# A change to a kernel

A Trainium2 kernel in raw Bass. Each change is traced through the code before it is run; then its result is given, and at the end why.

## The inputs

From the reference program:

~~~python
D_MODEL = 1024
BATCH = 1
SEQ = 256
DEPTH = 2
N_MEM = 256
HEAD_DIM = 64
ROT_DIM = HEAD_DIM // 4
ROPE_THETA = 500000.0
EPS = 1e-6
NEG_INF = -1e30
N_MIXERS = 3
A_HEADS = D_MODEL // HEAD_DIM
A_WIDTH = A_HEADS * HEAD_DIM
A_PATTERNS = ((128, 1), (512, 4), (2048, 16))
A_BLOCK = 64
B_HEADS = D_MODEL // (2 * HEAD_DIM)
B_WIDTH = B_HEADS * 2 * HEAD_DIM
B_QBLOCK = 128
C_HEADS = D_MODEL // HEAD_DIM
C_KV_HEADS = max(1, C_HEADS // 8)
C_GROUP = C_HEADS // C_KV_HEADS
C_Q_WIDTH = C_HEADS * HEAD_DIM
C_KV_WIDTH = C_KV_HEADS * HEAD_DIM
C_RADIUS = 128
C_BLOCK = 128
X_HEADS = 4
X_HEAD_DIM = D_MODEL // X_HEADS
_FF_RAW = -(-8 * D_MODEL // 3)
D_FF = -(-_FF_RAW // 256) * 256
N_A = len(range(0, DEPTH, N_MIXERS))
N_B = len(range(1, DEPTH, N_MIXERS))
N_C = len(range(2, DEPTH, N_MIXERS))
N_META = 16
DN_HEADS = 4
DN_DK = 128
DN_DV = 128
DN_KEY = DN_HEADS * DN_DK
DN_VAL = DN_HEADS * DN_DV
CONV_W = 4
CHUNK = 64
SA_HEADS = 8
SA_DH = 64
SA_W = SA_HEADS * SA_DH
def setup_inputs(seed=0):
    out = dict(first_inputs(seed))
    for name, value in second_inputs(seed + 1).items():
        if name != "x":
            out[name + "_2"] = value
    return out
def setup_inputs(seed=0):
    import zlib
    import numpy as np
    out = dict(_drawn_inputs(seed))
    spreads = {}
    factors = {'b_lam_q1': 5.668, 'dn_norm_g_2': 6.242, 'b_grp_2': 8.0, 'b_rtr_2': 4.083}
    for name, (base, spread) in spreads.items():
        noise = np.random.default_rng([zlib.crc32(name.encode()), seed]).standard_normal(out[name].shape)
        drawn = base * np.exp(spread * noise) if base else spread * noise
        out[name] = __import__('jax').numpy.asarray(drawn.astype(out[name].dtype))
    for name, factor in factors.items():
        out[name] = (out[name] * factor).astype(out[name].dtype)
    return out
~~~

## The kernel

This version passes the check below. Parts that the changes do not touch are left out, as marked.

~~~python
import math
from contextlib import ExitStack
import numpy as np
import concourse.bass as bass
from concourse import mybir
F32 = mybir.dt.float32
I32 = mybir.dt.int32
F32R = mybir.dt.float32r
U32 = mybir.dt.uint32
BF16 = mybir.dt.bfloat16
ALU = mybir.AluOpType
ACT = mybir.ActivationFunctionType
# ... lines 13 to 16 left out
S1 = 256
# ... lines 18 to 45 left out
TABLES2 = dict(triu=128, cos2=272, sin2=272, causal=816, decay=128, strict=128,
               levels=7 * 128, iota=32, group=32, edges=9, count=MAX_STEPS,
# ... lines 48 to 54 left out
def tables():
# ... lines 56 to 72 left out
    count = sum(((abs(q - k) % d == 0) & (abs(q - k) // d <= w // (2 * d))).astype(np.float64)
                for w, d in PATTERNS)
    m = np.where(count > 0, np.log(np.maximum(count, 1)) * math.sqrt(HD), NEG).astype(np.float32)
# ... lines 76 to 82 left out
    for n, (t0, c, _) in enumerate(QUERY):
# ... lines 84 to 91 left out
    two["count"][:] = np.arange(MAX_STEPS)
# ... lines 93 to 100 left out
def build(nc, A, out):
    ctx = ExitStack()
    with ctx:
# ... lines 104 to 120 left out
        def held(n):
            return acts[:, n * KT * S2:(n + 1) * KT * S2].rearrange("p (k t) -> p k t", k=KT)
        uT, oT, sq, hT = (held(n) for n in range(4))
        tab1 = sb("tables1", [P, W1])
        ones = sb("ones", [P, P])
# ... lines 126 to 151 left out
        ident = tab1[:, O1["ident"][0]:O1["ident"][0] + P]
        rot1 = tab1[:, O1["rot1"][0]:O1["rot1"][0] + P]
        rot2 = tab1[:, O1["rot2"][0]:O1["rot2"][0] + P]
        invf = tab1[:, O1["invf"][0]:O1["invf"][0] + 1]
        maskA = tab1[:, O1["maskA"][0]:O1["maskA"][0] + 2 * S1]
# ... lines 157 to 176 left out
        ps = ctx.enter_context(nc.psum_tensor("ps", [P, BANKS, BANK_W], F32))
# ... lines 178 to 264 left out
        count, slot_of, token = T2("count"), T2("slot_of"), T2("token")
# ... lines 266 to 419 left out
        use = [0] * BANKS
# ... lines 421 to 451 left out
        def parts(kind, g):
            per = 4 if kind == "A" else 2
            names = [("qk", g), ("qk", 4 + g), ("v", g)] if g < 4 else [("mk", c) for c in range(3)]
            m = per * (g - 1)
            return names, ([(what, m + i) for i in range(per)] for what in "STVNHQ")
        def mixer_order(kind):
            if kind == "A":
                order = [("qk", 0, 0), ("qk", 0, 1), ("memT",), ("qk", 4, 0), ("qk", 4, 1), ("norm",), ("mem",), ("v", 0, 0), ("rot", 0), ("rtok",),
                         ("v", 0, 1), ("rot", 4)]
            else:
                order = [("qk", 0, 0), ("qk", 0, 1), ("norm",), ("qk", 4, 0), ("rot", 0), ("qk", 4, 1), ("v", 0, 0), ("rtok",), ("rot", 4), ("v", 0, 1)]
# ... lines 463 to 473 left out
        def mixer_scalar_order(kind):
            order = [("qk", 0), ("split", "qk", 0), ("norm",)] if kind == "A" else [("norm",), ("qk", 0), ("split", "qk", 0)]
            order += [("qk", 4), ("split", "qk", 4), ("v", 0)]
# ... lines 477 to 528 left out
        for l in range(DEPTH):
# ... lines 530 to 532 left out
            n0 = 1 + 6 * l
            wkv = A["x_wkv"][l]
            for what, *at in mixer_order(kind):
                if what == "norm":
                    take("norm", n0)
# ... lines 538 to 541 left out
                elif what == "mem":
                    take("norm", 0)
# ... lines 544 to 554 left out
                elif at[1] == 0:
                    g = at[0]
                    take(what, l, g)
                    src = dict(qk=(w_in, 0), v=(w_in, 2048), mk=(wkv, 0))[what]
                    bay_chunk((what, l, g), cols(src[0], src[1] + 256 * g, src[1] + 256 * g + 256), (what, l, g))
            for g in range(4):
                take("o", l, g)
                if g == 1:
                    take("norm", n0 + 1)
                bay_chunk(("o", l, g), cols(w_out, 256 * g, 256 * g + 256), ("o", l, g))
            for c in range(4):
                if c == 3:
                    take("norm", n0 + 2)
# ... lines 568 to 586 left out
            take("norm", n0 + 3)
            gu = A["w_gate_up"][l]
            for c in range(11):
                take("g", l, c)
                take("u", l, c)
                if c == 0:
                    take("norm", n0 + 4)
# ... lines 594 to 596 left out
            for g in range(4):
                take("d", l, g)
                if g == 1:
                    take("norm", n0 + 5)
# ... lines 601 to 611 left out
        take("metaT")
# ... lines 613 to 621 left out
        UP, ROWS, Y0 = 0, (1, 2), 3
        def up_use(s, l, nth):
            return s * 3 + (3 * l + 3 + nth)
        def row_use(s, l, nth):
            return s * 2 + (l + 1 + nth)
# ... lines 627 to 645 left out
        for l in range(DEPTH):
            w2in = A["w_in_2"][l]
            take("sm", l)
# ... lines 649 to 707 left out
            take("mu", l, 0)
            take("va", l, 0)
            take("rt", l)
# ... lines 711 to 713 left out
            take("rk", l)
            loop_entry[l] = list(use)
            chunk_order.append(("experts", l, None))
            for s_ in range(SLOTS):
                last_tile[s_] = ("mu", l, 1)
            take("mu", l, 1)
            take("va", l, 1)
# ... lines 721 to 725 left out
        def _(sp):
            sp.dma_start(tab1[:, :], A["tables1"]).then_inc(x_in, 16)
# ... lines 728 to 733 left out
            for n, (k, src, _) in enumerate(bay_order):
# ... lines 735 to 758 left out
            for slot, parts, last, *more in chunk_order:
# ... lines 760 to 769 left out
                if slot == "experts":
# ... lines 771 to 777 left out
                    for g in range(8):
                        for m in ((0, 1, 4, 5, 6, 7, 2, 3, 8, 9, 10, 11) if g == 0 else range(12)):
# ... lines 780 to 806 left out
                            elif g0 >= 0 and m0 == 8:
                                end = sp.value_load(steps[0:1, l, g0 + 1:g0 + 2], min_val=1, max_val=1000)
                                sp.wait_ge(loop_full[ROWS[1]], row_use(end, l, 0))
                            expert_load(g, m)
                    if l == 0:
                        b, u = tiles[("rt", 0)]
# ... lines 813 to 826 left out
        def _(pe):
            def begin(*key):
                b, u = tiles[key]
                if u > 1:
                    pe.wait_ge(free[b], u - 1)
                return b
# ... lines 833 to 851 left out
            def project(key, src, halves=(0, 1)):
                w = split_weights(*key)
                b = begin(*key) if 0 in halves else tiles[key][0]
# ... lines 855 to 863 left out
            def project_values(key, halves=(0, 1)):
                w = split_weights(*key)
                b = begin(*key) if 0 in halves else tiles[key][0]
# ... lines 867 to 875 left out
            def project_rows(l, m):
                key = ("xo_rows", l, m)
                w = split_weights(*key)
                if m == 0:
                    for c in range(4):
                        begin("xo", l, c)
# ... lines 882 to 895 left out
            def project_tok(key, slot, src, t0, tn):
                b = begin(*key)
# ... lines 898 to 901 left out
            def sum_squares(n, sem_, base, groups, width):
                b = begin("norm", n)
                for k in range(KT):
                    if k % (KT // groups) == 0:
                        pe.wait_ge(sem_, base + k // (KT // groups) + 1)
                    last = nc.tensor.matmul(ps[:, b, 0:width], ones[:, :], sq[:, k, 0:width],
                                            start=(k == 0), stop=(k == KT - 1))
                last.then_inc(full[b], 1)
            def sum_branch(n, base, g, eps_row=False):
                b = begin("norm", n) if g == 0 else tiles[("norm", n)][0]
                if eps_row and g == 0:
                    nc.tensor.matmul(ps[:, b, 0:S1], ones[0:1, :], eps_u[0:1, :], start=True, stop=False)
                pe.wait_ge(post_sq, base + g + 1)
                for k in (2 * g, 2 * g + 1):
                    last = nc.tensor.matmul(ps[:, b, 0:S1], ones[:, :], sq[:, k, 0:S1],
                                            start=(k == 0 and not eps_row), stop=(k == KT - 1))
                if g == 3:
                    last.then_inc(full[b], 1)
            def attention(l, kind, what, m):
                base_s = {"A": 0, "B": 20, "X": 16 if l == 0 else 28}[kind]
                if what == "S":
                    for c in range(score_tiles(kind)):
                        b = begin("S", l, kind, m, c)
                        for j in range(2):
                            o = ps[:, b, j * S1:(j + 1) * S1]
                            if kind == "X":
                                for a in range(2):
                                    last = nc.tensor.matmul(o, qT[:, 2 * m + a, j * P:(j + 1) * P],
                                                            kT[:, 2 * m + a, :], start=(a == 0), stop=(a == 1))
                            else:
                                ft, p0 = (m // 2, HD * (m % 2)) if kind == "A" else (m, HD * c)
                                last = nc.tensor.matmul(o, qT[p0:p0 + HD, ft, j * P:(j + 1) * P],
                                                        kT[p0:p0 + HD, ft, :], start=True, stop=True)
                        last.then_inc(full[b], 1)
                elif what == "T":
                    pe.wait_ge(p_ready, base_s + m + 1)
                    b = begin("T", l, kind, m)
                    s, c = place(kind, m)
                    for j in range(2):
                        for kt in range(2):
                            last = nc.tensor.transpose(ps[:, b, kt * S1 + j * P:kt * S1 + (j + 1) * P],
                                                       probs[:, s, c, j * S1 + kt * P:j * S1 + (kt + 1) * P],
                                                       ident)
                    last.then_inc(full[b], 1)
                else:
                    pe.wait_ge(pt_ready, base_s + m + 1)
                    pT = probsT[:, m % 2, :]
                    if kind == "A":
                        p0 = HD * (m % 2)
                        b = begin("V", l, kind, m) if m % 2 == 0 else tiles[("V", l, kind, m - 1)][0]
                        for kt in range(2):
                            last = nc.tensor.matmul(ps[p0:p0 + HD, b, 0:S1], vt[:, kt, HD * m:HD * m + HD],
                                                    pT[:, kt * S1:(kt + 1) * S1], start=(kt == 0), stop=(kt == 1))
                        if m % 2:
                            last.then_inc(full[b], 1)
                    else:
                        b = begin("V", l, kind, m)
                        nv = 1 if kind == "B" else 2
                        for nt in range(nv):
                            for kt in range(2):
                                v0 = P * (nv * m + nt)
                                last = nc.tensor.matmul(ps[:, b, nt * S1:(nt + 1) * S1], vt[:, kt, v0:v0 + P],
                                                        pT[:, kt * S1:(kt + 1) * S1], start=(kt == 0), stop=(kt == 1))
                        last.then_inc(full[b], 1)
            def turn_rows(name, src):
                for c in range(4):
                    b = begin(name, c)
                    for a in range(2):
                        for t in range(2):
# ... lines 971 to 982 stand in the diff
                return r12(oH[:, k, :]), r12(oT[:, k, 0:S1])
            for l in range(DEPTH):
                kind = "AB"[l]
                n0 = 1 + 6 * l
                p0 = 1 + 3 * l
                def u_tiles(p, of):
                    seen = set()
                    def src(k):
                        if k % 2 == 0 and k not in seen:
                            seen.add(k)
                            pe.wait_ge(u_ready, 4 * p + k // 2 + 1)
                        return of(k)
                    return src
                def memory_u(k):
                    if k % 2 == 0:
                        pe.wait_ge(mem_u, 4 * l + k // 2 + 1)
                    return u_of(k)
                src = u_tiles(p0 - 1, u_of)
                per = 4 if kind == "A" else 2
                turned_at = [g for what, *at in mixer_order(kind) if what == "qk" and at[1] == 1 for g in at[:1]]
                for what, *at in mixer_order(kind):
                    if what == "qk":
                        project(("qk", l, at[0]), src, at[1:])
                    elif what == "v":
                        project_values(("v", l, at[0]), at[1:])
                    elif what == "mk":
                        project(("mk", l, at[0]), memory_u if at == [0, 0] else u_of, at[1:])
                    elif what == "norm":
                        sum_squares(n0, pre_sq, 2 * (p0 - 1), 2, S1)
                    elif what == "memT":
                        pe.wait_ge(mem_in, 16 * 13)
                        turn_rows("memT", memin)
                        b = begin("gT2")
                        for n in range(DEPTH):
                            last = nc.tensor.transpose(ps[:, b, 81 * n:81 * n + 81], grows[0:81, 1 + n, :], ident[0:81, 0:81])
                        last.then_inc(full[b], 1)
                    elif what == "mem":
                        pe.wait_ge(mem_sq, 1)
                        b = begin("norm", 0)
                        for k in range(KT):
                            last = nc.tensor.matmul(ps[:, b, 0:S1], ones[:, :], yT[:, k, 0:S1], start=(k == 0), stop=(k == KT - 1))
                        last.then_inc(full[b], 1)
                    elif what == "rot":
                        g = at[0]
                        pe.wait_ge(q_raw, 8 * l + turned_at.index(g) + 1)
                        b = begin("rot", l, g)
                        qk = (qT if g < 4 else kT)[:, 2 * (g % 4):2 * (g % 4) + 2, :].rearrange("p a t -> p (a t)")
                        nc.tensor.matmul(ps[:, b, :], rot1, qk, start=True, stop=True).then_inc(full[b], 1)
                    elif what == "rtok":
                        pe.wait_ge(late_ready, p0)
                        b = begin("rtok", l)
                        for t in range(2):
                            last = nc.tensor.transpose(ps[:, b, t * P:(t + 1) * P], rstd_u[:, t * P:(t + 1) * P], ident)
                        last.then_inc(full[b], 1)
                    elif what == "ss":
                        pe.wait_ge(sub_sq, 8)
                        b = begin("ss")
                        for h in range(KT):
                            last = nc.tensor.matmul(ps[0:KT, b, 0:S1], head_of[:, 7 - h:15 - h], sq[:, h, 0:S1],
                                                    start=(h == 0), stop=(h == KT - 1))
                        last.then_inc(full[b], 1)
                    elif what == "sub":
                        pe.wait_ge(sub_root, 1)
                        for c in range(4):
                            b = begin("sub", c)
                            for a in range(2):
                                last = nc.tensor.matmul(ps[:, b, a * S1:(a + 1) * S1], ident[0:KT, 2 * c + a:2 * c + a + 1].broadcast_to([KT, P]),
                                                        rstd[0:KT, 0:S1], start=True, stop=True)
                            last.then_inc(full[b], 1)
                    else:
                        m = at[0]
                        if what == "S" and m % per == 0:
                            pe.wait_ge(qk_ready, 8 * l + 2 * (m // per + 1))
                        if what == "V" and m % per == 0:
                            pe.wait_ge(v_ready, 8 * l + m // per + 1)
                        attention(l, kind, what, m)
                if kind == "B":
                    pe.wait_ge(sub_done, 4)
                else:
                    pe.wait_ge(o_ready, 8)
                for g in range(4):
                    project(("o", l, g), o_src)
                    if g:
# ... lines 1066 to 1071 stand in the diff
                        sum_branch(n0 + 1, 12 * l, 3)
                src = u_tiles(p0, o_src)
                pe.wait_ge(xqk_raw, 4 * l + 4)
                for what, m in memory_order():
                    if what == "xq":
                        project(("xq", l, m), src)
                    elif what == "xo":
                        pe.wait_ge(o_ready, O_DONE[(l, "X")] - 3 + m)
                        project_rows(l, m)
                    else:
                        if what == "S":
                            pe.wait_ge(xq_ready, 4 * l + m + 1)
                        if what == "V" and m == 0:
                            pe.wait_ge(v_ready, 8 * l + 8)
                        attention(l, "X", what, m)
# ... lines 1087 to 1092 stand in the diff
                    project(("u", l, c), src)
                    if c == 0:
                        sum_squares(n0 + 4, pre_sq, 2 * (p0 + 1), 2, S1)
                pe.wait_ge(late_ready, p0 + 2)
                for g in range(4):
                    b = begin("d", l, g)
                    for a in range(3):
                        w = split_weights("d", l, g, a)
                        for nt in range(2):
                            for k in range(8 * a, min(8 * a + 8, FT)):
                                if g == 0 and nt == 0 and k % 2 == 0:
                                    pe.wait_ge(hid_ready, 11 * l + k // 2 + 1)
                                if nt == 0:
                                    rest_of(("d", l, g, a), k - 8 * a)
                                at = (k - 8 * a) * 256 + nt * P
                                last = split_products(ps[:, b, nt * S1:(nt + 1) * S1], [x[:, at:at + P] for x in w],
                                                      (r12(hidH(k)[:, 0, :]), r12(hid[:, k, :])),
                                                      start=(k == 0 and nt == 0), stop=(k == FT - 1 and nt == 1))
                        last.then_inc(full[b] if a == 2 else full[BANKS], 1)
# ... lines 1112 to 1117 stand in the diff
            for k in range(KT):
                last = nc.tensor.transpose(ps[:, b, 16 * k:16 * k + 16], meta_rows[:, k * P:(k + 1) * P], ident[0:16, 0:16])
            last.then_inc(full[b], 1)
            def project2(key, slot, at, step, dst_n=S2):
                b = begin(*key)
                for k in range(KT):
                    last = nc.tensor.matmul(ps[:, b, 0:S2], ring[:, slot, at + k * step:at + k * step + P], hT[:, k, :],
                                            start=(k == 0), stop=(k == KT - 1))
                last.then_inc(full[b], 1)
            def each_head(key, fn):
                b = begin(*key)
                for h in range(DH):
                    last = fn(b, h)
                last.then_inc(full[b], 1)
            def sum_features(key, src, arrived, base, each=4):
                b = begin(*key)
                for k in range(KT):
                    if k % each == 0:
                        pe.wait_ge(arrived, base + k // each + 1)
                    last = nc.tensor.matmul(ps[:, b, 0:S2], ones[:, :], src[:, k, :], start=(k == 0), stop=(k == KT - 1))
                last.then_inc(full[b], 1)
            for l in range(DEPTH):
                if l == 0:
                    pe.wait_ge(h_ready, 24)
                    pe.wait_ge(meta_ready, 1)
                else:
                    pe.wait_ge(ln_done, 2)
                pe.wait_ge(small_in, 48 * (l + 1))
                b = begin("sm", l)
                for n, (t0, L) in enumerate(TOK):
                    for k in range(KT):
                        last = nc.tensor.matmul(ps[0:L, b, 16 * n:16 * n + 16], hT[:, k, t0:t0 + L], small_w[:, k, 128:144],
                                                start=(k == 0), stop=(k == KT - 1))
                for k in range(KT):
                    last = nc.tensor.matmul(ps[0:32, b, 48:64], hT[:, k, 240:272], small_w[:, k, 128:144], start=(k == 0), stop=(k == KT - 1))
                last.then_inc(full[b], 1)
                def rotated(which):
                    for what, nm, i, j in rot_tiles(which):
                        if what == "proj":
                            if nm == "ik":
                                b = begin("proj", l, nm, i)
                                for k in range(KT):
                                    last = nc.tensor.matmul(ps[:, b, 0:S2], small_w[:, k, 0:P], hT[:, k, :], start=(k == 0), stop=(k == KT - 1))
                                last.then_inc(full[b], 1)
                            else:
                                project2(("proj", l, nm, i), weights(nm, l), i * P, 512)
                        else:
                            pe.wait_ge(raw2, 13 * l + j + 1)
                            b = begin("rot2", l, nm, i)
                            nc.tensor.matmul(ps[:, b, 0:S2], rot2, dict(sq=qs, sk=ks, iq=iq, ik=ik)[nm][:, i, :],
                                             start=True, stop=True).then_inc(full[b], 1)
                rotated(INDEX)
                pe.wait_ge(rot_done, 13 * l + 5)
                for n, (t0, L, W) in enumerate(QUERY):
                    for h in range(SH):
                        p0 = HD * (h % 2)
                        b = begin("ix", l, n, h)
# ... lines 1175 to 1180 left out
                for i in range(8):
                    pe.wait_ge(l2_sq, 8 * l + i + 1)
                    b = begin("l2", l, i)
                    nc.tensor.matmul(ps[:, b, 0:S2], ones[:, :], sq[:, i, :], start=True, stop=True).then_inc(full[b], 1)
# ... lines 1185 to 1188 left out
                def scores_of(g):
                    n, odd, c0, H = GROUPS[g]
                    t0, L, W = QUERY[n]
                    b = begin("aS", l, g)
# ... lines 1193 to 1198 left out
                def turn_probs(g):
                    n, odd, c0, H = GROUPS[g]
                    pe.wait_ge(exp2, 8 * l + g + 1)
                    b = begin("aT", l, g)
# ... lines 1203 to 1207 left out
                def values_of(g):
                    n, odd, c0, H = GROUPS[g]
                    pe.wait_ge(pt2, 8 * l + g + 1)
                    b = begin("aV", l, g)
# ... lines 1212 to 1223 left out
                def turn_out(n):
                    pe.wait_ge(o_tok_ready, 8 * l + (2, 6, 8)[n])
                    b = begin("aO", l, n)
# ... lines 1227 to 1239 left out
                b = begin("gcc", l)
# ... lines 1241 to 1274 left out
                    if lv:
                        for n in live:
                            L = TOK[n][1]
                            pe.wait_ge(x_sb, xn[(lv, n)])
                            each_head(("Y", l, lv, n), lambda b, h: nc.tensor.matmul(
                                ps[0:L, b, h * P:h * P + L], TT[0:L, n, h * P:h * P + L], Xs[0:L, n, h * P:h * P + L], start=True, stop=True))
                            each_head(("Z", l, lv, n), lambda b, h: nc.tensor.matmul(
                                ps[0:L, b, h * P:h * P + L], Xs[0:L, n, h * P:h * P + L], TT[0:L, n, h * P:h * P + L], start=True, stop=True))
                    side_work(f"lv{lv}")
                pe.wait_ge(t_ready, sum(LV) * (l + 1))
                for n, (t0, L) in enumerate(TOK):
                    pe.wait_ge(kbe_ready, 3 * l + n + 1)
                    each_head(("W", l, n), lambda b, h: nc.tensor.matmul(
                        ps[:, b, h * P:h * P + L], k_be[0:L, n, h * P:(h + 1) * P], TT[0:L, n, h * P:h * P + L], start=True, stop=True))
                side_work("w")
                pe.wait_ge(tokens_ready, l + 1)
                for n, (t0, L) in enumerate(TOK):
                    if n:
                        pe.wait_ge(w_ready, 3 * l + n + 1)
                        pe.wait_ge(state_ready, 2 * l + n)
                    def new_values(b, h):
                        o = ps[0:L, b, h * P:(h + 1) * P]
                        last = nc.tensor.matmul(o, TT[0:L, n, h * P:h * P + L], v_beta[0:L, n, h * P:(h + 1) * P], start=True, stop=(n == 0))
                        if n:
                            last = nc.tensor.matmul(o, w_T[:, n, h * P:h * P + L], state[:, h * P:(h + 1) * P], start=False, stop=True)
                        return last
                    each_head(("vn", l, n), new_values)
                    side_work(f"vn{n}")
                    pe.wait_ge(vn_ready, 3 * l + n + 1)
                    def outputs(b, h):
                        o = ps[:, b, h * P:h * P + L]
                        if n:
                            nc.tensor.matmul(o, state[:, h * P:(h + 1) * P], cv_qk[:, h, t0:t0 + L], start=True, stop=False)
                        return nc.tensor.matmul(o, v_new[0:L, h * P:(h + 1) * P], QK[0:L, n, h * P:h * P + L], start=(n == 0), stop=True)
                    each_head(("od", l, n), outputs)
                    if n < 2:
                        each_head(("su", l, n), lambda b, h: nc.tensor.matmul(
                            ps[:, b, h * P:(h + 1) * P], k_tok[0:L, n, h * P:(h + 1) * P], v_new[0:L, h * P:(h + 1) * P], start=True, stop=True))
                        side_work(f"su{n}")
                side_work("od2")
                pe.wait_ge(on_sq, l + 1)
                for h in range(DH):
                    b = begin("on", l, h)
                    nc.tensor.matmul(ps[:, b, 0:S2], ones[:, :], sq[:, h, :], start=True, stop=True).then_inc(full[b], 1)
                side_work("on")
                pe.wait_ge(sa_ready, 3 * l + 3)
                wo_slots = [weights("wo", l, c) for c in range(2)]
                wo_banks = []
                def out_products(i, ks_):
                    b, s = wo_banks[i], wo_slots[i // 4]
                    for k in ks_:
                        at = k * 512 + (i % 4) * P
                        last = nc.tensor.matmul(ps[:, b, 0:S2], ring[:, s, at:at + P], oT[:, k, :], start=(k == 4), stop=(k == 3))
                    return last
                for i in range(KT):
                    wo_banks.append(begin("wo", l, i))
                    out_products(i, range(4, KT))
                pe.wait_ge(dn_done, 4 * l + 4)
# ... lines 1333 to 1339 stand in the diff
                for n, (t0, L) in enumerate(TOK):
                    for k in range(KT):
                        last = nc.tensor.matmul(ps[0:L, b, 36 * n:36 * n + 36], hT[:, k, t0:t0 + L], router_w[:, k, :],
                                                start=(k == 0), stop=(k == KT - 1))
                last.then_inc(full[b], 1)
                for n, (t0, L) in enumerate(TOK):
                    for c in range(2):
                        b = begin("ht", l, n, c)
# ... lines 1348 to 1353 stand in the diff
                    for a1 in range(a + 1):
                        last = nc.tensor.matmul(ps[0:La, b, a * NE:(a + 1) * NE], (strict if a1 == a else ones)[0:TOK[a1][1], 0:La],
                                                chosen[0:TOK[a1][1], a1, :], start=(a1 == 0), stop=(a1 == a))
                for a, (_, La) in enumerate(TOK):
                    last = nc.tensor.matmul(ps[:, b, 3 * NE:4 * NE], ones[0:La, :], chosen[0:La, a, :], start=(a == 0), stop=(a == 2))
                last.then_inc(full[b], 1)
                for b in range(BANKS):
                    pe.wait_ge(free[b], loop_entry[l][b])
                start = 0 if l == 0 else pe.value_load(steps[0:1, 0, 8:9], min_val=1, max_val=MAX_STEPS // 2)
                def begin_l(b, before):
                    pe.wait_ge(loop_free[b], before + 1)
                    return b
                def slots(s, before):
                    b = begin_l(UP, before)
                    for n, (t0, L) in enumerate(TOK):
                        last = nc.tensor.matmul(ps[:, b, 0:5], sel[0:L, n, :], slot_cols[0:L, n, 0:5], start=(n == 0), stop=(n == 2))
                    last.then_inc(loop_full[b], 1)
                def turn_rows(a, before):
                    b = begin_l(ROWS[a], before)
                    for k in range(4):
                        last = nc.tensor.transpose(ps[:, b, k * P:(k + 1) * P], x_rows[:, (4 * a + k) * P:(4 * a + k + 1) * P], ident)
                    last.then_inc(loop_full[b], 1)
                pe.wait_ge(sel_ready, start + (3 * l + 1))
                for b in range(Y0, BANKS):
                    last = nc.tensor.matmul(ps[:, b, :], zeros_b[:, 0:P], zeros_b[:, :], start=True, stop=False)
# ... lines 1379 to 1384 stand in the diff
                for a in range(2):
                    turn_rows(a, row_use(start, l, -1))
                pe.wait_ge(steps_ready, l + 1)
                def expert_step(s, g):
                    b = begin_l(UP, up_use(s, l, 0))
                    for k in range(KT):
                        if k % 4 == 0:
                            pe.wait_ge(xg_ready, s * 2 + (2 * l + k // 4 + 1))
                        for j in range(4):
                            last = nc.tensor.matmul(ps[32 * j:32 * j + 32, b, :].rearrange("p (a n) -> p a n", a=2),
                                                    x_g[:, k, 32 * j:32 * j + 32],
                                                    expert_weights(g, 2 * j, 2).rearrange("p (a k n) -> p k a n", a=2, k=KT)[:, k],
                                                    start=(k == 0), stop=(k == KT - 1))
                    last.then_inc(loop_full[b], 1)
                    pe.wait_ge(rows_in, s * 16 + 16 * (l + 2))
                    turn_rows(0, row_use(s, l, 0))
                    pe.wait_ge(ehid_ready, s + 1)
                    b = begin_l(UP, up_use(s, l, 1))
                    for f in range(2):
                        last = nc.tensor.transpose(ps[:, b, f * P:(f + 1) * P], e_hid[:, f * P:(f + 1) * P], ident)
                    last.then_inc(loop_full[b], 1)
                    turn_rows(1, row_use(s, l, 0))
                    for m in (8, 10):
                        pe.wait_ge(expert_in[pair_of(g, m)], expert_count(l, g, m))
                    pe.wait_ge(ehidT_ready, s + 1)
                    for a in range(2):
                        b = begin_l(ROWS[a], row_use(s, l, 1))
                        for f in range(2):
                            for j in range(4):
                                at = f * DM + a * 512
                                last = nc.tensor.matmul(ps[32 * j:32 * j + 32, b, :], e_hidT[:, f, 32 * j:32 * j + 32],
                                                        expert_weights(g, 8 + j)[:, at:at + 512], start=(f == 0), stop=(f == 1))
                        last.then_inc(loop_full[b], 1)
                    def add_out(i0):
                        for i, t0, t1, b, at in Y_PIECES:
                            if i0 <= i < i0 + 4:
                                nc.tensor.matmul(ps[:, b, at:at + t1 - t0], r12(e_out[:, i * P:(i + 1) * P]), r12(scatter[:, t0:t1]),
                                                 start=False, stop=False)
                                last = nc.tensor.matmul(ps[:, b, at:at + t1 - t0], r12(e_rest[:, i * P:(i + 1) * P]), r12(scatter[:, t0:t1]),
                                                        start=False, stop=False)
                        return last
                    pe.wait_ge(scatter_ready, s + 1)
                    pe.wait_ge(eout_ready, s * 2 + 1)
                    add_out(0)
                    pe.wait_ge(sel_ready, s + (3 * l + 4))
                    slots(s + 3, up_use(s, l, 2))
                    pe.wait_ge(eout_ready, s * 2 + 2)
                    add_out(4).then_inc(y_done, 1)
                for g in range(8):
                    lo = pe.value_load(steps[0:1, l, g:g + 1], min_val=0, max_val=MAX_STEPS - 1)
                    hi = pe.value_load(steps[0:1, l, g + 1:g + 2], min_val=1, max_val=MAX_STEPS - 3)
                    for m in (0, 2, 4, 6):
                        pe.wait_ge(expert_in[pair_of(g, m)], expert_count(l, g, m))
                    with nc.tensor.Fori(lo, hi) as s:
                        expert_step(s, g)
                for b in range(Y0, BANKS):
# ... lines 1441 to 1447 stand in the diff
                    b = begin("outT", t, c)
                    for a in range(4):
                        last = nc.tensor.transpose(ps[:, b, a * P:(a + 1) * P],
                                                   hx[:, 4 * c + a, t * P:(t + 1) * P], ident)
                    last.then_inc(full[b], 1)
        @block.scalar
        def _(act):
            def filled(*key):
                b, u = tiles[key]
                act.wait_ge(full[b], u)
                return b
            split = [0]
            def high_until(last):
                while split[0] < len(bay_order):
                    n = split[0]
                    if last is not None and n >= HIGH and n - HIGH > max(i for i, c in enumerate(bay_order) if c[2] == last):
                        return
                    if last is None and n >= HIGH:
                        return
                    if n >= HIGH:
                        b, u = tiles[bay_order[n - HIGH][2]]
                        act.wait_ge(full[b], u)
                    act.wait_ge(bay_loaded[n % RAW], 16 * (n // RAW + 1))
                    w = bay_order[n][0] * 256
                    nc.scalar.activation(r12(high[:, n % HIGH, 0:w]), raw[:, n % RAW, 0:w], ACT.Copy).then_inc(high_ready, 1)
                    split[0] += 1
            def squares_of(src, width, sem_):
                for a in range(2):
                    nc.scalar.activation(sq[:, 4 * a:4 * a + 4, 0:width], src[:, 4 * a:4 * a + 4, :],
                                         ACT.Square).then_inc(sem_, 1)
            def root(key, width, scale, eps, dst):
                b = filled(*key)
                nc.scalar.activation(dst, ps[:, b, 0:width], ACT.Sqrt, bias=eps, scale=scale).then_inc(free[b], 1)
            def norm_root(n, in_sum=False):
                if in_sum:
                    b = filled("norm", n)
                    nc.scalar.activation(std[:, 0:S1], ps[:, b, 0:S1], ACT.Sqrt, scale=1.0 / DM).then_inc(free[b], 1)
                else:
                    root(("norm", n), S1, 1.0 / DM, eps6[:, :], std[:, 0:S1])
                nc.scalar.drain().then_inc(std_ready, 1)
            def first_highs(count):
                while split[0] < count:
                    n = split[0]
                    act.wait_ge(bay_loaded[n % RAW], 16)
                    nc.scalar.activation(r12(high[:, n % HIGH, :]), raw[:, n % RAW, :], ACT.Copy).then_inc(high_ready, 1)
                    split[0] += 1
            def high_of_h(col, arrived, dst, ks=range(KT)):
                for k in ks:
                    if arrived is not None and k % 2 == 0:
                        act.wait_ge(h_ready, arrived + k // 2 + 1)
                    ins = nc.scalar.activation(r12(dst[:, k, :]), hx[:, k, :], ACT.Copy, scale=gains[:, col + k:col + k + 1])
                    if k % 2:
                        ins.then_inc(uh_ready, 1)
            def value_out(name, l, c):
                b = filled(name, l, c)
                if name == "v":
                    if c == 0:
                        act.wait_ge(rtok_ready, l + 1)
# ... lines 1506 to 1562 left out
            for l in range(DEPTH):
                kind = "AB"[l]
                n0 = 1 + 6 * l
# ... lines 1566 to 1576 left out
                for what, *at in mixer_scalar_order(kind):
                    if what in ("S", "T", "Q"):
                        attention(l, kind, what, *at)
                    elif what == "norm":
                        norm_root(n0)
                        if l == 0:
                            root(("norm", 0), S1, 1.0 / DM, eps6[:, :], rstd[:, 0:S1])
# ... lines 1584 to 1603 left out
                    else:
                        g = at[0]
                        b = filled(what, l, g)
                        dst = (qT if what == "qk" and g < 4 else kT)[:, 2 * (g % 4):2 * (g % 4) + 2, :].rearrange("p a t -> p (a t)")
                        nc.scalar.activation(dst, ps[:, b, :], ACT.Copy).then_inc(q_raw if what == "qk" else xqk_raw, 1)
# ... lines 1609 to 1612 left out
                norm_root(n0 + 1)
                high_of_h(32 + 8 * l, 12 * l, oH)
                squares_of(hx, S1, pre_sq)
                for c in range(1, 4):
                    value_out("mv", l, c)
                    if c == 2:
                        norm_root(n0 + 2)
# ... lines 1620 to 1625 left out
                norm_root(n0 + 3)
# ... lines 1627 to 1629 left out
                for c in range(11):
                    if c == 0:
# ... lines 1632 to 1634 left out
                        norm_root(n0 + 4)
# ... lines 1636 to 1639 left out
                norm_root(n0 + 5, True)
                if l == 1:
                    high_until(("d", l, 3))
            b = filled("metaT")
# ... lines 1644 to 1652 left out
            for l in range(DEPTH):
                b = filled("sm", l)
# ... lines 1655 to 1759 left out
                def layer_norm_act(j, src):
                    b = filled("mu", l, j)
# ... lines 1762 to 1766 left out
                    b = filled("va", l, j)
# ... lines 1768 to 1782 left out
                def turned(a, use_):
                    b = ROWS[a]
                    copy_l(b, use_, x_g[:, 4 * a:4 * a + 4, :], ps[:, b, :].rearrange("p (k c) -> p k c", k=4), xg_ready)
                for a in range(2):
                    turned(a, row_use(start, l, 0))
                act.wait_ge(steps_ready, l + 1)
                stop = act.value_load(steps[0:1, l, 8:9], min_val=1, max_val=MAX_STEPS - 3)
                with nc.scalar.Fori(start, stop) as s:
                    act.wait_ge(loop_full[UP], up_use(s, l, 1))
                    nc.scalar.activation(e_silu, ps[:, UP, 0:DE], ACT.Silu).then_inc(esilu_ready, 1)
                    turned(0, row_use(s, l, 1))
                    copy_l(UP, up_use(s, l, 2), e_hidT[:, :, :], ps[:, UP, 0:2 * P].rearrange("p (f c) -> p f c", f=2), ehidT_ready)
                    turned(1, row_use(s, l, 1))
                    for a in range(2):
                        act.wait_ge(loop_full[ROWS[a]], row_use(s, l, 2))
                        nc.scalar.activation(r12(e_out[:, 512 * a:512 * a + 512]), ps[:, ROWS[a], :], ACT.Copy).then_inc(ehi_ready, 1)
# ... lines 1799 to 1804 left out
        def _(pool):
            for n, (k, _, _) in enumerate(bay_order):
# ... lines 1807 to 1811 left out
            for l in range(DEPTH):
# ... lines 1813 to 1837 left out
                pool.wait_ge(loop_full[ROWS[1]], row_use(start, l, 0))
# ... lines 1839 to 1841 left out
                with nc.gpsimd.Fori(start, last) as s:
                    pool.wait_ge(loop_full[ROWS[1]], row_use(s, l, 1))
                    fetch(s + 2)
        @block.vector
        def _(dve):
# ... lines 1847 to 1971 left out
            nc.vector.memset(ones[:, :], 1.0).then_inc(memset_done, 1)
# ... lines 1973 to 2013 left out
            for l in range(DEPTH):
                kind = "AB"[l]
                n0 = 1 + 6 * l
                late_norm(n0)
# ... lines 2018 to 2026 left out
                for what, *at in mixer_vector_order(kind):
                    if what == "rot":
                        g = at[0]
                        b = filled("rot", l, g)
                        qk = (qT if g < 4 else kT)[:, 2 * (g % 4):2 * (g % 4) + 2, :]
# ... lines 2032 to 2034 left out
                        nc.vector.tensor_tensor(qk, qk, over(rope_u[:, 0, :], 2), ALU.mult)
                        settle()
                        nc.vector.tensor_tensor(qk, qk, tmp, ALU.add).then_inc(qk_ready, 1)
# ... lines 2038 to 2062 left out
                post_norm(n0 + 1, (p0, 32 + 8 * l, oT, oH))
                late_norm(n0 + 2)
# ... lines 2065 to 2072 left out
                post_norm(n0 + 3, (p0 + 1, 80 + 8 * l, uT, uH))
                late_norm(n0 + 4)
# ... lines 2075 to 2089 left out
                post_norm(n0 + 5, (p0 + 2, 8, uT, uH) if l == 0 else None)
# ... lines 2091 to 2111 left out
            for l in range(DEPTH):
# ... lines 2113 to 2328 left out
                b = filled("rt", l)
# ... lines 2330 to 2381 left out
                b = filled("rk", l)
# ... lines 2383 to 2419 left out
                nc.vector.tensor_tensor(started[:, :, :], count.unsqueeze(2).broadcast_to([P, MAX_STEPS, 8]),
# ... lines 2421 to 2431 left out
                nc.vector.scalar_tensor_tensor(out=pass_at[:, :], in0=pass_at[:, :], scalar=starts[:, 0:1], in1=count,
# ... lines 2433 to 2445 left out
                with nc.vector.Fori(start, stop) as s:
# ... lines 2447 to 2457 left out
                    for a in range(2):
                        half = slice(512 * a, 512 * a + 512)
                        dve.wait_ge(ehi_ready, s * 2 + (a + 1))
                        nc.vector.tensor_tensor(r12(e_rest[:, half]), ps[:, ROWS[a], :], r12(e_out[:, half]).bitcast(F32), ALU.subtract)\
                            .then_inc(eout_ready, 1)
                        nc.vector.drain().then_inc(loop_free[ROWS[a]], 1)
# ... lines 2464 to 2490 left out
~~~

## The check

Each version is built for the chip and then run in the instruction-level simulator with its race detector on. The run must end, and the outputs must be finite and agree with the reference within bounds. A version can fail by a data race, a semaphore race, a deadlock, NaN or inf, wrong values, a read of memory that it has not written, or a refusal by the build. The simulator fills memory that was never written with NaN and refuses most reads of bytes that still belong to an earlier tile. The race detector takes semaphore waits and drains, with what follows from them, as order. Queue order serves between TensorE's matmuls and transposes, except in the row-tile case below; on another engine it does not order a compute instruction's write after an earlier compute instruction's read, whatever the distance. It also counts as data races, when nothing orders them, two engines on one PSUM bank and 32-partition quadrant, reads included; two matmuls from different row tiles of one tiling mode into one bank and quadrant; and two Pool instructions in which different Q7 cores both read or both write the same 16 partitions, the cores being counted from each operand's start partition. A wait on an engine's compute instruction covers its earlier compute instructions. Most reads of SBUF or PSUM bytes last written under another tensor's name are refused, padding included.

## Change 1, to the kernel above

~~~diff
--- before.py
+++ after.py
@@ -971,12 +971,17 @@
                             last = nc.tensor.transpose(ps[:, b, a * S1 + t * P:a * S1 + (t + 1) * P],
                                                        src[:, t, (2 * c + a) * P:(2 * c + a + 1) * P], ident)
                     last.then_inc(full[b], 1)
+            def hold_clock(b, count):
+                for _ in range(count):
+                    nc.tensor.matmul(ps[:, b, 0:S1], ones[:, :], held, start=True, stop=True)
+            held = tab1[:, 0:S1]
             pe.wait_ge(x_in, 32)
             turn_rows("xT", xin)
             pe.wait_ge(gain_in, 16 * 8)
             b = begin("gT")
             nc.tensor.transpose(ps[:, b, 0:113], grows[0:113, 0, :], ident[0:113, 0:113]).then_inc(full[b], 1)
             pe.wait_ge(memset_done, 1)
+            hold_clock(begin("qk", 0, 0), 10)
             def u_of(k):
                 return r12(uH[:, k, :]), r12(uT[:, k, 0:S1])
             def o_src(k):
@@ -1066,6 +1071,7 @@
                         sum_branch(n0 + 1, 12 * l, g - 1)
                 for c in range(4):
                     if c == 3:
+                        hold_clock(begin("norm", n0 + 2), 8)
                         sum_squares(n0 + 2, pre_sq, 2 * p0, 2, S1)
                     project_values(("mv", l, c))
                     if c == 0:
@@ -1087,6 +1093,7 @@
                 for g in range(3):
                     sum_branch(n0 + 3, 12 * l + 4, g)
                 sum_branch(n0 + 3, 12 * l + 4, 3)
+                hold_clock(begin("g", l, 0), 13)
                 src = u_tiles(p0 + 1, u_of)
                 for c in range(11):
                     project(("g", l, c), src)
@@ -1112,6 +1119,7 @@
                     if g:
                         sum_branch(n0 + 5, 12 * l + 8, g - 1, True)
                 sum_branch(n0 + 5, 12 * l + 8, 3, True)
+                hold_clock(begin(*(("metaT",) if l else ("qk", 1, 0))), 20 if l else 15)
             pe.wait_ge(const2_in[0], 16 * 9)
             pe.wait_ge(meta_in, 16)
             b = begin("metaT")
@@ -1333,7 +1341,9 @@
                 for i in range(KT):
                     out_products(i, range(4)).then_inc(full[wo_banks[i]], 1)
                 sum_features(("mu", l, 0), hT, mix_ready, 9 * l, each=1)
+                hold_clock(begin("va", l, 0), 5)
                 sum_features(("va", l, 0), sq, ln_sq, 4 * l)
+                hold_clock(begin("rt", l), 15)
                 pe.wait_ge(ln_done, 2 * l + 1)
                 pe.wait_ge(router_in, 32 * (l + 1))
                 b = begin("rt", l)
@@ -1348,6 +1358,7 @@
                         for k in range(4):
                             last = nc.tensor.transpose(ps[0:L, b, k * P:(k + 1) * P], hT[:, 4 * c + k, t0:t0 + L], ident)
                         last.then_inc(full[b], 1)
+                hold_clock(begin("rk", l), 12)
                 pe.wait_ge(comb_ready, l + 1)
                 b = begin("rk", l)
                 for a, (_, La) in enumerate(TOK):
@@ -1379,6 +1390,7 @@
                 last.then_inc(y_done, 1)
                 for n in range(3):
                     if n:
+                        hold_clock(begin_l(ROWS[0], row_use(start, l, -1)), 17 if n == 1 else 4)
                         pe.wait_ge(sel_ready, start + (3 * l + 1 + n))
                     slots(start + n, up_use(start, l, n - 3))
                 pe.wait_ge(rows_in, start * 16 + 16 * (l + 1))
@@ -1441,7 +1453,10 @@
                     last = nc.tensor.matmul(ps[:, b, :], zeros_b[:, 0:P], zeros_b[:, :], start=False, stop=True)
                 last.then_inc(y_done, 1)
                 sum_features(("mu", l, 1), yacc, mix_ready, 9 * l + 8, each=KT)
+                hold_clock(begin("va", l, 1), 5)
                 sum_features(("va", l, 1), sq, ln_sq, 4 * l + 2)
+                if l == 0:
+                    hold_clock(begin("sm", 1), 15)
             pe.wait_ge(ln_done, 4)
             for t in range(2):
                 for c in range(2):
~~~

### Trace

1. The hunks, in order.
 - Hunk 1 defines `hold_clock(b, count)`, which issues `count` matmuls of `ones` by `held` into `ps[:, b, 0:S1]`, sets `held = tab1[:, 0:S1]`, and issues 10 in the bank of `("qk",0,0)`.
 - Hunk 2 issues 8 in the bank of `("norm", n0+2)`.
 - Hunk 3 issues 13 in that of `("g",l,0)`.
 - Hunk 4 issues 15 in `("qk",1,0)` (l=0) or 20 in `("metaT",)` (l=1).
 - Hunk 5 issues 5 in `("va",l,0)` and 15 in `("rt",l)`.
 - Hunk 6 issues 12 in `("rk",l)`.
 - Hunk 7 issues 17 and 4 in `ROWS[0]` (bank 1) before the second and third `slots`.
 - Hunk 8 issues 5 in `("va",l,1)` and, for l=0, 15 in `("sm",1)`.
 No semaphore is incremented by any of them.

2. Names and operands. `held` is also a function in `build`: `def held(n)`. Does the assignment break it? It makes `held` local to the PE function; `uT, oT, sq, hT = (held(n) for n in range(4))` has already run in the outer scope, and no printed PE line calls `held(...)`. `hold_clock` reads `held` only when called, after its assignment. Shapes: stationary `ones` [128,128], moving [128,256], output [128,256] fp32, half of one 2 KiB bank. `sum_squares` prints the same form with `sq[:, k, 0:width]`. All is fp32, so no F32R rounding is involved.

3. Who writes the operands? `tab1` comes from `sp.dma_start(tab1[:, :], A["tables1"]).then_inc(x_in, 16)`, and `pe.wait_ge(x_in, 32)` stands above the first hold. `ones` comes from `memset(ones[:, :], 1.0).then_inc(memset_done, 1)`, and the first hold stands just below `pe.wait_ge(memset_done, 1)`. Any later writer of `tab1` columns 0 to 255 would sit in left-out lines; the printed code shows none, and `ident` and `rot2`, views of the same tensor, are read in the second half. Even a mask entry of -1e30, summed over 128 rows, would give about -1.3e32, still finite in fp32.

4. Can leftover products reach an output? Each real tile starts its columns with `start=True`: `sum_squares` at k == 0, `sum_features` at k == 0, the `sm`, `rt` and `rk` matmuls at their first k. For `metaT` the transposes overwrite. The Trainium skill's PSUM page says a first-flag matmul clears the bits of the whole bank in the quadrants it writes; does a hold therefore break a group open in its bank? The hold sits before the tile's own first matmul, and PE has already closed any earlier tile's group in that bank, so no group is open there. Bank 1 in hunk 7 is not among the accumulating banks, `range(Y0, BANKS)` = 3..7, nor is it `UP` = 0.

5. Does `begin` twice on one key damage a count? `begin` only looks up `tiles[key]` and waits `free[b] >= u - 1`; it changes nothing. `full[b]` rises only at the real `then_inc`, so a reader cannot be released by a hold.

6. Does an earlier `free` wait make a cycle? That needs PE work between hold and real tile which the awaited release depends on. Hunk 1: `("qk",0,0)` is the first entry of `mixer_order("A")`. Hunks 2 and 3: the real tile follows at once. Hunk 4: after layer 0 comes layer 1, kind B, whose first entry is `("qk",0,0)`, hence key `("qk",1,0)`; after layer 1 `begin("metaT")` is next. Hunk 5: `va` at once, `rt` after two waits. Hunk 6: only `comb_ready` stands between. Hunk 8: `va` at once; `sm` of layer 1 after `ln_done` and `small_in`. In all of them only waits lie between, and PE stood at both waits before anyway. The swapped order of two waits adds no cycle.

7. Hunk 7 is different: `slots(start+1)` and `slots(start+2)` lie between the hold and `turn_rows(0, row_use(start, l, -1))`. The threshold is `row_use(start,l,-1) + 1`. For l=0, start=0: 0·2 + (0+1-1) + 1 = 1. `slots(0)` waits on UP with `up_use(0,0,-3) + 1` = 1, so an initial credit exists for UP; the line giving ROWS its credit is left out, and `turn_rows` requires the same value. For l=1 the threshold is 2·start + 2. Layer 0 used `ROWS[0]` once at entry and twice per step, 2·start + 1 releases, plus the credit: 2·start + 2, reached exactly. Those releases come from layer 0's readers, such as `nc.vector.drain().then_inc(loop_free[ROWS[a]], 1)`, so the later slots are not needed. The two holds (n=1 and n=2) wait for the same value and consume nothing.

8. Is the bank free of normal-tile readers there? `pe.wait_ge(free[b], loop_entry[l][b])` runs over all banks before `start`, and `loop_entry[l] = list(use)` is taken after `take("rk", l)`, so `rk` counts too.

9. Hunk 8 needs more, since `free[b]` does not count loop uses. Could `va` or `sm` sit in a bank whose last loop reader still runs? The hold follows `sum_features(("mu", l, 1), yacc, mix_ready, 9 * l + 8, each=KT)`, whose first matmul waits for `mix_ready` 9l+9. The ROWS banks: ACT's reads end in `ehi_ready`, DVE waits on it, and DVE's own read increments `eout_ready`, for which PE waits in `expert_step`. UP: ACT's reads feed `ehidT_ready`, also awaited. The last `slots(s+3)` in UP is not read in ACT's printed loop, and Pool has no PSUM access, which leaves DVE, ahead of its work on `yacc`. The writer of `mix_ready` is left out; if it is DVE, the wait covers that read and the Y banks. For `sm`, the `ln_sq` waits of `va` add more order.

10. Row tiles. A hold uses all 128 rows; the `metaT` transposes contract over 16 partitions. Is that a conflict of row tiles? The check names different row tiles of one tiling mode; a full-array tile and a small one at row 0 are different modes. Both start at row 0, both are TensorE instructions, and MATMULs complete in program order according to the skill's TensorE page. The K=1 `eps_u` matmul followed by K=128 ones in one bank has the same shape of order. The other holds meet K=128 matmuls.

11. Bank conflicts with earlier readers in hunks 2 to 6: moving a write ahead of waits such as `comb_ready` or `ln_done` removes incidental order. What stays is `free[b]`. In `root` it is on the reading instruction itself: `.then_inc(free[b], 1)`; for `rt`, the preceding `va` also waited on `mix_ready` and `ln_sq`. No printed reader touches a tile after releasing it.

12. Weighing. Nothing found fails on printed lines. The added matmuls are dummies keeping the array busy, with results overwritten where the real tiles write, and uncounted. The riskiest new access is the `va`/`sm` hold after the expert loop, closed as far as printed by the `mix_ready` wait inside `mu`; next comes the early `ROWS[0]` hold, closed by `begin_l` with the count 2·start + 2. What could still upset it is a left-out rewrite of `tab1` or a late initial credit. The forecast is a pass.

Verdict before the run: it passes the check (chance of passing: 88 in 100).

### Result

The version passed the check. It also gave the right result on a Trainium2 chip.

## Why change 1 passed

A near version failed with a data race:

~~~text
PsumBankConflict: PSUM bank conflict (core 0): DVE READ(ps) and the earlier PE WRITE(ps) both use PSUM bank 0, partitions 0-31, and nothing orders them: the earlier instruction is PE instruction #8860 and engine DVE is only synchronized with PE instructions through #8842.
Prior Instruction I-12058 :  PE Matmult wait:S[psum_free0]>=58 out=[dt.float32@ps_set:[[4096, 128], [1, 256]]] in=[dt.float32@tables1_set:[[897, 128], [1, 256]], dt.float32@ones_set:[[128, 128], [1, 128]]] start_tensor_calc=True stop_tensor_calc=True tile_size=(128, 128) tile_position=(0, 0) 
[cut]
~~~

From that version to this one:

~~~diff
--- before.py
+++ after.py
@@ -1453,5 +1453,4 @@
                     last = nc.tensor.matmul(ps[:, b, :], zeros_b[:, 0:P], zeros_b[:, :], start=False, stop=True)
                 last.then_inc(y_done, 1)
-                hold_clock(begin("mu", l, 1), 5)
                 sum_features(("mu", l, 1), yacc, mix_ready, 9 * l + 8, each=KT)
                 hold_clock(begin("va", l, 1), 5)
~~~

Every added product lands in a tile's bank before that tile's own first product; where that is a printed matmul it starts with `start=True`, and in `metaT` and `ROWS[0]` it is a transpose, so the dummy values are overwritten wherever the tile itself writes.

The delicate place is the end of the expert loop. Loop users release banks through `loop_free`, while `begin` waits only on `free[b]`, so `begin` does not cover DVE's last loop read of bank 0 (`UP`). In this version no PE write there after the loop comes ahead of the real `mu` sum. `sum_features(("mu", l, 1), yacc, mix_ready, 9 * l + 8, each=KT)` waits at k = 0 for `mix_ready` 9l+9 before it writes, and the new `va` and `sm` holds come after it.

The near version put `hold_clock(begin("mu", l, 1), 5)` ahead of that wait. Its message shows a PE matmul of `tables1` by `ones`, waiting only on `psum_free0` >= 58, and an unordered DVE read in bank 0. That read is likely of the last `slots(s + 3)`; the message does not print it. The rule, two engines on one PSUM bank and quadrant without order, comes from the check and the message; the PSUM page states the same collision for the chip. The near version on a chip: not run.

The trace in hindsight. Step 9 decided it: `free[b]` leaves loop uses out, and `mu`'s `mix_ready` wait covers DVE's read. That rested on a guess, "if it is DVE", because the writer is left out; the near run and the pass together support it. Step 3's open doubt, a left-out rewrite of `tab1`, produced no reported fault.

False or unshown steps:
- Step 4: "Each real tile starts its columns with `start=True`" is wider than what the printed lines show. The first products in `ROWS[0]` are transposes, as in `metaT`, and the start flags of the `qk` and `g` tiles stand in left-out lines.
- Step 6: "after layer 1 `begin("metaT")` is next". Taken literally this is wrong: the waits on `const2_in[0]` and `meta_in` stand between, as the step's closing sentence allows.
- Step 10: "The other holds meet K=128 matmuls". The `rk` matmuls contract over `TOK[a1][1]` partitions, which cannot be 128 for all three tiles of 272 tokens.
- Step 11: "the preceding `va` also waited on `mix_ready` and `ln_sq`". `va` waits on `ln_sq`; `mix_ready` is `mu`'s wait.

To carry over. When filler matmuls are put into a bank ahead of a tile's data wait, check whether the remaining bank wait covers every earlier reader, including loop readers counted on another semaphore.
